# A change to a kernel

A Trainium2 kernel in Tile for eight cores. Each change is traced through the code before it is run; then its result is given, and at the end why.

## The inputs

From the reference program:

~~~python
D_MODEL = 1024
BATCH = 1
SEQ = 2048
DEPTH = 1
EXPAND = 2
D_INNER = EXPAND * D_MODEL
D_SB = D_INNER // 2
D_SSD = D_INNER - D_SB
SB_HEAD_DIM = 64
SB_HEADS = D_SB // SB_HEAD_DIM
SB_BLOCK = 128
SSD_HEAD_DIM = 64
SSD_HEADS = D_SSD // SSD_HEAD_DIM
SSD_GROUPS = 2
SSD_STATE = 128
SSD_CHUNK = 128
CONV_W = 4
CONV_DIM = D_SSD + 2 * SSD_GROUPS * SSD_STATE
D_IN_PROJ = 4 * D_SB + D_SSD + CONV_DIM + SSD_HEADS
EPS = 1e-6
kernel_name = "hymba_stickbreaking_ssd_layer"
_drawn_inputs = setup_float32
def setup_float32(seed: int = 0) -> dict:
    key = jax.random.key(0)
    ks = jax.random.split(key, 14)
    f32 = jnp.float32
    x = jax.random.normal(ks[0], (BATCH, SEQ, D_MODEL), f32)
    norm_w = 1.0 + 0.02 * jax.random.normal(ks[1], (DEPTH, D_MODEL), f32)
    w_in = jax.random.normal(ks[2], (DEPTH, D_MODEL, D_IN_PROJ), f32) * D_MODEL ** -0.5
    q_norm_w = 1.0 + 0.02 * jax.random.normal(ks[3], (DEPTH, SB_HEAD_DIM), f32)
    k_norm_w = 1.0 + 0.02 * jax.random.normal(ks[4], (DEPTH, SB_HEAD_DIM), f32)
    conv_w = jax.random.normal(ks[5], (DEPTH, CONV_W, CONV_DIM), f32) * CONV_W ** -0.5
    conv_b = 0.01 * jax.random.normal(ks[6], (DEPTH, CONV_DIM), f32)
    u = jax.random.uniform(ks[7], (DEPTH, SSD_HEADS), f32)
    dt0 = jnp.exp(u * (math.log(0.1) - math.log(0.001)) + math.log(0.001))
    dt_bias = dt0 + jnp.log(-jnp.expm1(-dt0))
    A_log = jnp.log(jax.random.uniform(ks[8], (DEPTH, SSD_HEADS), f32, minval=1.0, maxval=16.0))
    D_skip = 1.0 + 0.02 * jax.random.normal(ks[9], (DEPTH, SSD_HEADS), f32)
    sb_norm_w = 1.0 + 0.02 * jax.random.normal(ks[10], (DEPTH, D_SB), f32)
    ssd_norm_w = 1.0 + 0.02 * jax.random.normal(ks[11], (DEPTH, D_SSD), f32)
    w_out = jax.random.normal(ks[12], (DEPTH, D_INNER, D_MODEL), f32) * D_INNER ** -0.5
    return {"x": x, "norm_w": norm_w, "w_in": w_in, "q_norm_w": q_norm_w,
            "k_norm_w": k_norm_w, "conv_w": conv_w, "conv_b": conv_b,
            "dt_bias": dt_bias, "A_log": A_log, "D_skip": D_skip,
            "sb_norm_w": sb_norm_w, "ssd_norm_w": ssd_norm_w, "w_out": w_out}
def setup_float32(seed=0):
    import zlib
    import numpy as np
    out = dict(_drawn_inputs(seed))
    spreads = {}
    factors = {'q_norm_w': 8.0,
     'k_norm_w': 8.0,
     'conv_b': 7.279,
     'D_skip': 7.032,
     'sb_norm_w': 5.843,
     'ssd_norm_w': 5.686}
    for name, (base, spread) in spreads.items():
        noise = np.random.default_rng([zlib.crc32(name.encode()), seed]).standard_normal(out[name].shape)
        drawn = base * np.exp(spread * noise) if base else spread * noise
        out[name] = __import__('jax').numpy.asarray(drawn.astype(out[name].dtype))
    for name, factor in factors.items():
        out[name] = (out[name] * factor).astype(out[name].dtype)
    return out
def setup_inputs():
    return {k: jnp.asarray(v).astype(jnp.bfloat16) for k, v in setup_float32(0).items()}
~~~

## The kernel

This version passes the check below.

~~~python
from concourse import bass, mybir
F32 = mybir.dt.float32
BF = mybir.dt.bfloat16
AF = mybir.ActivationFunctionType
ALU = mybir.AluOpType
AX = mybir.AxisListType
EPS = 1e-6
NEG = -29952.0
def input_shard_spec():
    return {}
def hi16(ap):
    names = " ".join("abcd"[i] for i in range(len(ap.shape) - 2))
    v = ap.bitcast(BF)
    return v.rearrange(f"p {names} (f two) -> p {names} f two", two=2)[..., 1]
def kernel(tc, ins, outs):
    nc = tc.nc
    x, w_in, w_out, out = ins["x"], ins["w_in"], ins["w_out"], outs[0]
    PS = bass.MemoryType.PSUM
    groups = [list(range(8))]
    pid = nc.sync.partition_id()
    pid_act = nc.scalar.partition_id()
    from contextlib import ExitStack
    es = ExitStack()
    with es, nc.allow_non_contiguous_dma(reason="small parameter loads"):
        cst = es.enter_context(tc.tile_pool(name="cst", bufs=1))
        per = es.enter_context(tc.tile_pool(name="per", bufs=1))
        ps = es.enter_context(tc.tile_pool(name="ps", bufs=1, space=PS))
        spp = es.enter_context(tc.tile_pool(name="spp", bufs=1))
        lat = spp
        def k2(name, shape, dt=F32):
            return spp.tile(shape, dt, name=name, tag="k2", bufs=8)
        def mmt(name, dt=F32, tag="mm", bufs=2):
            return ps.tile([128, 512 if dt == F32 else 1024], dt, name=name, tag=tag, bufs=bufs)
        st = per.tile([128, 2, 2, 1024], BF, name="st", tag="st", bufs=1)
        xo = st[:, 0]
        nc.sync.dma_start(out=xo[:, 0, :], in_=x[0, bass.ds(pid * 128, 128), :])
        nc.scalar.dma_start(out=xo[:, 1, :], in_=x[0, bass.ds(pid_act * 128 + 1024, 128), :])
        xr = per.tile([128, 2, 1024], BF, name="xr")
        ident = cst.tile([128, 128], BF, name="ident")
        nc.gpsimd.memset(ident[:], 0.0)
        nc.gpsimd.affine_select(out=ident[:], in_=ident[:], compare_op=ALU.not_equal, fill=1.0, base=0, pattern=[[-1, 128]], channel_multiplier=1)
        mhalf = cst.tile([128, 8], F32, name="mhalf")
        nc.vector.memset(mhalf[:], -0.5)
        nw = cst.tile([128, 8], BF, name="nw")
        nc.sync.dma_start(out=nw[:], in_=ins["norm_w"][0, :].rearrange("(k p) -> p k", p=128))
        W1 = per.tile([128, 8, 386], BF, name="W1", tag="W1", bufs=1)
        W2 = per.tile([128, 8, 256], BF, name="W2", tag="W2", bufs=1)
        W3 = per.tile([128, 8, 384], BF, name="W3", tag="W3", bufs=1)
        grp = pid // 4
        def wload(dst, off):
            n = dst.shape[2]
            return nc.sync.dma_start(out=dst, in_=w_in[0, :, bass.ds(off, n)].rearrange("(k p) c -> p k c", p=128))
        for s in range(3):
            wload(W1[:, :, s * 128:(s + 1) * 128], pid * 128 + s * 1024)
        wload(W1[:, :, 384:386], pid * 2 + 6656)
        qkw = cst.tile([128, 2], BF, name="qkw")
        hp = cst.tile([128, 3, 2], BF, name="hp")
        cw = cst.tile([128, 3, 5], BF, name="cw")
        onw = cst.tile([128, 16], BF, name="onw")
        def rsq(dst, src, scale, n):
            nc.gpsimd.tensor_scalar(out=dst, in0=src, scalar1=scale, scalar2=EPS, op0=ALU.mult, op1=ALU.add)
            nc.gpsimd.tensor_tensor(out=dst, in0=dst, in1=mhalf[:, 0:n], op=ALU.pow)
        def late_loads(behind):
            ld = []
            for h in range(2):
                ld.append(nc.sync.dma_start(out=qkw[h * 64:h * 64 + 64, 0:1], in_=ins["q_norm_w"][0, :].rearrange("(p o) -> p o", o=1)))
                ld.append(nc.sync.dma_start(out=qkw[h * 64:h * 64 + 64, 1:2], in_=ins["k_norm_w"][0, :].rearrange("(p o) -> p o", o=1)))
            for i, nm in enumerate(("dt_bias", "A_log", "D_skip")):
                ld.append(nc.sync.dma_start(out=hp[:, i, :], in_=ins[nm][0:1, bass.ds(pid * 2, 2)].to_broadcast([128, 2])))
            ld.append(wload(W3[:, :, 0:128], pid * 128 + 5120))
            ld.append(wload(W3[:, :, 128:256], grp * 128 + 6144))
            ld.append(wload(W3[:, :, 256:384], grp * 128 + 6400))
            for i, off in enumerate((pid * 128, grp * 128 + 1024, grp * 128 + 1280)):
                ld.append(nc.sync.dma_start(out=cw[:, i, 0:4], in_=ins["conv_w"][0, :, bass.ds(off, 128)].rearrange("w p -> p w")))
                ld.append(nc.sync.dma_start(out=cw[:, i, 4:5], in_=ins["conv_b"][0, bass.ds(off, 128)].rearrange("(p o) -> p o", o=1)))
            for s in range(2):
                ld.append(wload(W2[:, :, s * 128:(s + 1) * 128], pid * 128 + (3 + s) * 1024))
            for Q in range(4):
                ld.append(nc.sync.dma_start(out=xr[64 * (Q % 2):64 * (Q % 2) + 64, Q // 2, :], in_=x[0, bass.ds(pid * 64 + Q * 512, 64), :]))
            ld.append(nc.sync.dma_start(out=onw[:, 0:8], in_=ins["sb_norm_w"][0, :].rearrange("(k p) -> p k", p=128)))
            ld.append(nc.sync.dma_start(out=onw[:, 8:16], in_=ins["ssd_norm_w"][0, :].rearrange("(k p) -> p k", p=128)))
            for i in ld:
                tc.add_manual_dep(i.ins, behind.ins.name, mybir.DependencyInfo(mybir.DependencyClass.Sync, mybir.DependencyReason.DATA), reason="behind the all-gather")
        hT = [per.tile([128, 8, 8, 128], BF, name=f"hT{p}", tag="big", bufs=2) for p in range(2)]
        hown = [st[:, 1, p, :].rearrange("p (k t) -> p k t", k=8) for p in range(2)]
        for p in range(2):
            ssx = cst.tile([128, 1], F32, name=f"ssx{p}")
            hn = k2("hn", [128, 1024], BF)
            nc.scalar.activation(hn[:], xo[:, p, :], AF.Square, accum_out=ssx[:])
            rx = cst.tile([128, 1], F32, name=f"rx{p}")
            rsq(rx[:], ssx[:], 1.0 / 1024, 1)
            nc.vector.tensor_scalar(out=hn[:], in0=xo[:, p, :], scalar1=rx[:], scalar2=None, op0=ALU.mult)
            tpp = mmt("tpx", BF)
            for k in range(8):
                nc.tensor.transpose(tpp[:, k * 128:(k + 1) * 128], hn[:, k * 128:(k + 1) * 128], ident[:])
            hw = nc.vector.tensor_tensor(out=hown[p], in0=tpp[:].rearrange("p (k t) -> p k t", k=8),
                                         in1=nw[:].unsqueeze(2).to_broadcast([128, 8, 128]), op=ALU.mult)
            with tc.collective(replica_groups=groups, shared_outs=[hT[p][:]], sems=1) as cc:
                (rs,) = cc.sems
                inc = cc.remote_dma_broadcast_einops(hT[p][:].rearrange("p r k t -> p r (k t)"), st[:, 1, p, :], remote_sem=rs, repeat="R p f -> S p R f")
                cc.wait_inc(rs, inc, acquire=[hT[p][:]])
        def h_tile(T, k):
            return hT[T // 8][:, T % 8, k, :]
        late_loads(hw)
        ones = cst.tile([128, 128], BF, name="ones")
        nc.vector.memset(ones[:], 1.0)
        nones = cst.tile([128, 128], BF, name="nones")
        nc.vector.memset(nones[:], -1.0)
        ntri = cst.tile([128, 128], BF, name="ntri")
        nc.gpsimd.affine_select(out=ntri[:], in_=nones[:], compare_op=ALU.is_gt, fill=0.0, base=0, pattern=[[-1, 128]], channel_multiplier=1)
        zero = cst.tile([128, 128], BF, name="zero")
        nc.vector.memset(zero[:], 0.0)
        sbmask = cst.tile([128, 128], BF, name="sbmask")
        nc.gpsimd.affine_select(out=sbmask[:], in_=zero[:], compare_op=ALU.is_gt, fill=NEG, base=0, pattern=[[1, 128]], channel_multiplier=-1)
        sdmask = cst.tile([128, 128], BF, name="sdmask")
        nc.gpsimd.affine_select(out=sdmask[:], in_=zero[:], compare_op=ALU.is_ge, fill=NEG, base=0, pattern=[[1, 128]], channel_multiplier=-1)
        onesf = cst.tile([128, 128], F32, name="onesf")
        nc.vector.memset(onesf[:], 1.0)
        triuf = cst.tile([128, 128], F32, name="triuf")
        nc.gpsimd.affine_select(out=triuf[:], in_=onesf[:], compare_op=ALU.is_ge, fill=0.0, base=0, pattern=[[1, 128]], channel_multiplier=-1)
        triu = cst.tile([128, 128], BF, name="triu")
        nc.vector.tensor_copy(triu[:], triuf[:])
        qz = [per.tile([128, 2048], BF, name=f"qz{h}") for h in range(2)]
        for h in range(2):
            nc.vector.memset(qz[h][64 - 64 * h:128 - 64 * h, :], 0.0)
        kT = per.tile([128, 2048], BF, name="kT")
        v = per.tile([128, 16, 128], BF, name="v")
        dtr = per.tile([128, 16, 2], F32, name="dtr")
        wqk = cst.tile([128, 1], F32, name="wqk")
        nc.vector.tensor_scalar(out=wqk[:], in0=qkw[:, 0:1], scalar1=qkw[:, 1:2], scalar2=0.125, op0=ALU.mult, op1=ALU.mult)
        def proj_qkv(T):
            acc = mmt("pqkv")
            for k in range(8):
                nc.tensor.matmul(acc[:, 0:386], lhsT=h_tile(T, k), rhs=W1[:, k, :], start=(k == 0), stop=(k == 7))
            rs_ = k2("raw", [128, 2, 4, 64])
            raw, sq = rs_[:, 0], rs_[:, 1]
            rf = raw.rearrange("p a b -> p (a b)")
            nc.scalar.copy(rf, acc[:, 0:256])
            nc.scalar.copy(v[:, T, :], acc[:, 256:384])
            nc.vector.tensor_tensor(out=dtr[:, T, :], in0=acc[:, 384:386], in1=hp[:, 0, :], op=ALU.add)
            nc.scalar.activation(sq.rearrange("p a b -> p (a b)"), rf, AF.Square)
            ss = cst.tile([128, 4], F32, name="ssq", tag="ssq", bufs=4)
            nc.vector.tensor_reduce(ss[:], sq, axis=AX.X, op=ALU.add)
            rq = cst.tile([128, 4], F32, name="rq", tag="rq", bufs=4)
            rsq(rq[:], ss[:], 1.0 / 64, 4)
            qn = spp.tile([128, 4, 64], BF, name="qn", tag="qn", bufs=3)
            nc.vector.tensor_tensor(out=qn[:], in0=raw, in1=rq[:].unsqueeze(2).to_broadcast([128, 4, 64]), op=ALU.mult)
            return qn
        def turn_qk(T, qn):
            tq = mmt("tq", BF, tag="tp", bufs=1)
            qf = qn[:].rearrange("p a b -> p (a b)")
            nc.tensor.transpose(tq[:, 0:128], qf[:, 0:128], ident[:])
            nc.tensor.transpose(tq[:, 128:256], qf[:, 128:256], ident[:])
            sl = slice(T * 128, T * 128 + 128)
            for h in range(2):
                hs = slice(64 * h, 64 * h + 64)
                nc.vector.tensor_scalar(out=qz[h][hs, sl], in0=tq[hs, 0:128], scalar1=wqk[hs, :], scalar2=None, op0=ALU.mult)
            nc.scalar.copy(kT[:, sl], tq[:, 128:256])
        xbc = [per.tile([128, 2048], BF, name=f"xbc{i}") for i in range(3)]
        cwf = cst.tile([128, 3, 5], F32, name="cwf")
        nc.vector.tensor_copy(cwf[:], cw[:])
        nc.vector.tensor_scalar(out=cwf[:, :, 4:5], in0=cwf[:, :, 4:5], scalar1=0.5, scalar2=None, op0=ALU.mult)
        dgs = {}
        U = {}
        def proj_xbc(i, q4):
            if q4 == 0:
                dgs[i] = spp.tile([128, 4, 128], BF, name="dg", tag="dg", bufs=2)
                for t in range(4):
                    nc.vector.tensor_scalar(out=dgs[i][:, t, :], in0=ident[:], scalar1=cwf[:, i, t:t + 1], scalar2=None, op0=ALU.mult)
            acc = mmt("pc")
            for k in range(8):
                nc.tensor.matmul(acc[:], lhsT=W3[:, k, i * 128:(i + 1) * 128], rhs=hT[q4 // 2][:, 4 * (q4 % 2):4 * (q4 % 2) + 4, k, :], start=(k == 0), stop=(k == 7))
            u = spp.tile([128, 516], BF, name="U", tag="U", bufs=3)
            if q4 == 0:
                nc.vector.memset(u[:, 0:3], 0.0)
            else:
                nc.vector.tensor_copy(u[:, 0:3], U[i, q4 - 1][:, 512:515])
            nc.scalar.copy(u[:, 3:515], acc[:])
            U[i, q4] = u
        def conv(i, q4):
            cv = mmt("cv")
            for t in range(4):
                nc.tensor.matmul(cv[:], lhsT=dgs[i][:, t, :], rhs=U[i, q4][:, t:t + 512], start=(t == 0), stop=(t == 3))
            nc.scalar.activation(xbc[i][:, 512 * q4:512 * q4 + 512], cv[:], AF.Identity, bias=cwf[:, i, 4:5], scale=0.5)
        zh = per.tile([128, 16, 256], BF, name="zh", tag="st", bufs=1)
        def proj_z(T):
            acc = mmt("pz")
            for k in range(8):
                nc.tensor.matmul(acc[:, 0:256], lhsT=h_tile(T, k), rhs=W2[:, k, :], start=(k == 0), stop=(k == 7))
            nc.vector.tensor_scalar(out=zh[:, T, :], in0=acc[:, 0:256], scalar1=0.5, scalar2=None, op0=ALU.mult)
        Et = {}
        def alloc_e(Q):
            if Q == 3:
                e3 = per.tile([128, 6, 2048], BF, name="e3", tag="e3", bufs=1)
            for J in range(Q + 1):
                for h in range(2):
                    if J == Q:
                        Et[Q, J, h] = per.tile([128, 1280], BF, name=f"E{Q}{J}{h}", tag="Ed", bufs=4)[:]
                    elif Q == 3:
                        Et[Q, J, h] = e3[:, 2 * J + h, :]
                    else:
                        Et[Q, J, h] = per.tile([128, 2048], BF, name=f"E{Q}{J}{h}", tag="Eo", bufs=4)[:]
        DOFF = [0, 512, 896, 1152]
        def evw(Q, J, h, b):
            if J == Q:
                return Et[Q, J, h][:, DOFF[b]:DOFF[b] + 512 - 128 * b], 128 * b
            return Et[Q, J, h][:, 512 * b:512 * b + 512], 0
        G = {}
        Yd = {}
        class Step:
            def __init__(self, u, Q, j1, h):
                self.u, self.Q, self.j1, self.h = u, Q, j1, h
                self.diag = j1 >= 4 * Q
                self.offs = [max(0, 128 * (j - 4 * Q)) for j in (j1, j1 - 1)]
            def first(self):
                S = spp.tile([128, 1024], F32, name="S", tag="S", bufs=4)
                self.z, self.S = [], []
                at = 0
                Q, h = self.Q, self.h
                for a in range(2):
                    j, off = self.j1 - a, self.offs[a]
                    n = 512 - off
                    z = mmt("z", tag=f"z{self.u % 2}", bufs=2)
                    nc.tensor.matmul(z[:, 0:n], lhsT=kT[:, j * 128:(j + 1) * 128], rhs=qz[h][:, Q * 512 + off:Q * 512 + 512], start=True, stop=True)
                    if self.diag:
                        nc.tensor.matmul(z[:, 0:128], lhsT=ident[:], rhs=sbmask[:], start=False, stop=True, skip_group_check=True)
                    nc.scalar.activation(S[:, at:at + n], z[:, 0:n], AF.Softplus)
                    self.z.append(z)
                    self.S.append(S[:, at:at + n])
                    at += n
                self.out = None
                self.Y = [None, self.S[0]]
                if self.diag:
                    last = self.j1 % 4 == 1
                    if last:
                        self.Y[0] = Yd[Q, h]
                        self.Y[1] = self.grow(Yd[Q, h], self.S[0])
                    if not last or Q > 0:
                        self.out = Yd[Q, h] = self.grow(self.Y[1], self.S[1])
                elif self.j1 > 1:
                    Y = k2("Y", [128, 512])
                    nc.gpsimd.tensor_tensor(out=Y[:], in0=self.S[0], in1=self.S[1], op=ALU.add)
                    self.out = Y[:]
            def grow(self, Y, S):
                n = S.shape[1]
                Y2 = k2("Y", [128, 512])
                nc.gpsimd.tensor_copy(Y2[:, 0:128], S[:, 0:128])
                nc.gpsimd.tensor_tensor(out=Y2[:, 128:n], in0=Y, in1=S[:, 128:n], op=ALU.add)
                return Y2[:, 0:n]
            def second(self):
                for a in range(2):
                    z, S, Y = self.z[a], self.S[a], self.Y[a]
                    n = S.shape[1]
                    nc.tensor.matmul(z[:, 0:n], lhsT=ntri[:], rhs=hi16(S), start=False, stop=True, skip_group_check=True)
                    if Y is not None:
                        nc.tensor.matmul(z[:, n - Y.shape[1]:n], lhsT=nones[:], rhs=hi16(Y), start=False, stop=True, skip_group_check=True)
                    j = self.j1 - a
                    nc.vector.tensor_tensor(out=evw(self.Q, j // 4, self.h, j % 4)[0], in0=z[:, 0:n], in1=S, op=ALU.subtract)
        def carry(Q, J, Ys):
            cs = mmt("cs", tag="cs", bufs=1)
            for h in range(2):
                for i in range(4):
                    nc.tensor.matmul(cs[:, h * 4 + i:h * 4 + i + 1], lhsT=hi16(Ys[h][:, i * 128:(i + 1) * 128]), rhs=ones[:, 0:1], start=True, stop=True)
            if J == 2 * Q:
                G[Q] = cst.tile([128, 6, 8], F32, name=f"R{Q}")
                nc.vector.tensor_copy(G[Q][:, J - 1, :], cs[:, 0:8])
            else:
                nc.vector.tensor_tensor(out=G[Q][:, J - 1, :], in0=cs[:, 0:8], in1=G[Q][:, J, :], op=ALU.add)
        def gates(Q):
            z4 = zh[:, 4 * Q:4 * Q + 4, :]
            th = k2("th", [128, 4, 256], BF)
            nc.scalar.activation(th[:], z4, AF.Tanh)
            nc.vector.scalar_tensor_tensor(out=z4, in0=th[:], scalar=1.0, in1=z4, op0=ALU.add, op1=ALU.mult)
        def silu_xbc(i, hf):
            xb = xbc[i][:, 1024 * hf:1024 * hf + 1024]
            th = k2("th", [128, 1024], BF)
            nc.scalar.activation(th[:], xb, AF.Tanh)
            nc.vector.scalar_tensor_tensor(out=xb, in0=th[:], scalar=1.0, in1=xb, op0=ALU.add, op1=ALU.mult)
        grecv = [[lat.tile([128, 8, 2, 64], BF, name=f"gr{i}{p}") for p in range(2)] for i in range(2)]
        def exchange(i, Q, gsend):
            dst = grecv[i][Q // 2][:, :, Q % 2, :]
            with tc.collective(replica_groups=groups, shared_outs=[dst], sems=1) as cc:
                (rs,) = cc.sems
                inc = cc.remote_dma_broadcast_einops(dst, gsend[:], remote_sem=rs, rearrange="R p S f -> S p R f")
                cc.wait_inc(rs, inc, acquire=[dst])
        def send4(i, g, Q):
            tp = mmt("tg", BF, tag="tp", bufs=1)
            for a in range(4):
                nc.tensor.transpose(tp[:, a * 128:(a + 1) * 128], g[:, a, :], ident[:])
            gsend = lat.tile([128, 8, 64], BF, name="gs", tag="gs", bufs=2)
            nc.vector.tensor_copy(gsend[:].rearrange("p a b -> p (a b)"), tp[:, 0:512])
            exchange(i, Q, gsend)
        oacc, Gq = {}, {}
        def exp_g(Q):
            if Q > 0:
                Gq[Q] = cst.tile([128, 6, 2, 4], F32, name=f"G{Q}")
                nc.scalar.activation(Gq[Q][:, 0:2 * Q].rearrange("p a b c -> p (a b c)"), G[Q][:, 0:2 * Q, :].rearrange("p a b -> p (a b)"), AF.Exp, scale=-1.0)
        def exp_e(Q, J, h):
            E = Et[Q, J, h]
            nc.scalar.activation(E, E, AF.Exp)
        def pv(Q, J, half):
            o = mmt("o")
            ov = o[:].rearrange("p (i h d) -> p i h d", i=4, h=2)
            for i in range(4):
                for h in range(2):
                    bs = [b for b in half if J < Q or b <= i]
                    for n, b in enumerate(bs):
                        e, off = evw(Q, J, h, b)
                        nc.tensor.matmul(ov[:, i, h, :], lhsT=e[:, i * 128 - off:i * 128 - off + 128], rhs=v[:, 4 * J + b, 64 * h:64 * h + 64],
                                         start=(n == 0), stop=(n == len(bs) - 1))
            if J == Q:
                oacc[Q] = lat.tile([128, 4, 2, 64], F32, name="oacc", tag="oacc", bufs=2)
                nc.vector.tensor_copy(oacc[Q][:], ov)
            else:
                acc = oacc[Q]
                tmp = k2("otmp", [128, 4, 2, 64])
                gb = Gq[Q][:, 2 * J + half[0] // 2, :, :].rearrange("p h i -> p i h").unsqueeze(3).to_broadcast([128, 4, 2, 64])
                nc.vector.tensor_tensor(out=tmp[:], in0=ov, in1=gb, op=ALU.mult)
                nc.gpsimd.tensor_tensor(out=acc[:], in0=acc[:], in1=tmp[:], op=ALU.add)
        def pv_list(Q):
            r = [(0.9, lambda: pv(Q, Q, (0, 1, 2, 3)))]
            for J in range(Q - 1, -1, -1):
                for half in ((2, 3), (0, 1)):
                    r.append((0.6, lambda J=J, half=half: pv(Q, J, half)))
            return r
        def attn_end(Q):
            g = lat.tile([128, 4, 128], BF, name="gsb", tag="g", bufs=2)
            nc.vector.tensor_tensor(out=g[:], in0=oacc[Q][:].rearrange("p i h d -> p i (h d)"), in1=zh[:, 4 * Q:4 * Q + 4, 0:128], op=ALU.mult)
            return lambda: send4(0, g, Q)
        dts = per.tile([128, 32], F32, name="dts")
        ab = cst.tile([128, 2], F32, name="ab")
        dtb = dts[:].rearrange("p (a b) -> p a b", b=2)
        dA = lat.tile([128, 16, 2], F32, name="dA")
        dAh = lat.tile([128, 32], BF, name="dAh")
        dAl = lat.tile([128, 32], BF, name="dAl")
        acs = lat.tile([128, 32], F32, name="acs")
        ea = lat.tile([128, 16, 2], F32, name="ea")
        de = lat.tile([128, 16, 2], F32, name="de")
        dec = lat.tile([128, 16, 2], F32, name="dec")
        diagD = cst.tile([128, 128], BF, name="diagD")
        state = lat.tile([128, 128], F32, name="state")
        fl = lambda t: t[:].rearrange("p a b -> p (a b)")
        def ssd_setup():
            nc.scalar.activation(ab[:], hp[:, 1, :], AF.Exp)
            nab = cst.tile([128, 2], F32, name="nab")
            nc.vector.tensor_scalar(out=nab[:], in0=ab[:], scalar1=-1.0, scalar2=None, op0=ALU.mult)
            nc.vector.tensor_tensor(out=dA[:], in0=dtb, in1=nab[:].unsqueeze(1).to_broadcast([128, 16, 2]), op=ALU.mult)
            nc.vector.tensor_copy(dAh[:], fl(dA))
            nc.vector.tensor_tensor(out=dAl[:], in0=fl(dA), in1=dAh[:], op=ALU.subtract)
            a1 = mmt("a1", tag="cs", bufs=1)
            nc.tensor.matmul(a1[:, 0:32], lhsT=triuf[:], rhs=fl(dA), start=True, stop=True)
            a2 = mmt("a2")
            nc.tensor.matmul(a2[:, 0:32], lhsT=onesf[:], rhs=fl(dA), start=True, stop=True)
            nc.vector.tensor_copy(acs[:], a1[:, 0:32])
            dd = lat.tile([128, 32], F32, name="dd")
            nc.vector.tensor_tensor(out=dd[:], in0=a2[:, 0:32], in1=acs[:], op=ALU.subtract)
            nc.scalar.activation(fl(de), dd[:], AF.Exp)
            nc.scalar.activation(fl(ea), acs[:], AF.Exp)
            nc.scalar.activation(fl(dec), a2[:, 0:32], AF.Exp)
            for h in range(2):
                hsl = slice(64 * h, 64 * h + 64)
                nc.vector.tensor_scalar(out=diagD[:, hsl], in0=ident[:, hsl], scalar1=hp[:, 2, h:h + 1], scalar2=None, op0=ALU.mult)
            nc.vector.memset(state[:], 0.0)
        Lt, wts, xds = {}, {}, {}
        La = [per.tile([128, 4, 2, 2, 128], BF, name=f"L{i}", tag=f"W{1 + 2 * i}", bufs=1) for i in range(0)]
        def ssd_seg(p2):
            c2 = 2 * p2
            if p2 % 4 == 0:
                La.append(per.tile([128, 4, 2, 2, 128], BF, name=f"L{p2 // 4}", tag=("W1", "W3")[p2 // 4], bufs=1))
            ar = mmt("ar")
            for a in range(4):
                ch = c2 * 2 + a
                sl = ar[:, a * 128:(a + 1) * 128]
                nc.tensor.matmul(sl, lhsT=dAh[:, ch:ch + 1].to_broadcast([128, 128]), rhs=triu[:], start=True, stop=False)
                nc.tensor.matmul(sl, lhsT=dAl[:, ch:ch + 1].to_broadcast([128, 128]), rhs=triu[:], start=False, stop=False)
                nc.tensor.matmul(sl, lhsT=ident[:], rhs=sdmask[:], start=False, stop=True)
            seg = k2("seg", [128, 4, 128])
            nc.vector.tensor_tensor(out=seg[:], in0=ar[:].rearrange("p (a t) -> p a t", a=4), in1=acs[:, c2 * 2:c2 * 2 + 4].unsqueeze(2).to_broadcast([128, 4, 128]), op=ALU.subtract)
            Lt[p2] = La[p2 // 4][:, p2 % 4], seg
        def ssd_exp(p2):
            L, seg = Lt[p2]
            nc.scalar.activation(L.rearrange("p c h t -> p (c h t)"), seg[:].rearrange("p a t -> p (a t)"), AF.Exp)
        def ssd_a(p2):
            cb = mmt("cb")
            for a in range(2):
                cs = slice((2 * p2 + a) * 128, (2 * p2 + a) * 128 + 128)
                nc.tensor.matmul(cb[:, a * 128:a * 128 + 128], lhsT=xbc[1][:, cs], rhs=xbc[2][:, cs], start=True, stop=True)
            wt = lat.tile([128, 2, 2, 128], BF, name="wt", tag="wt", bufs=2)
            nc.vector.tensor_tensor(out=wt[:], in0=cb[:, 0:256].rearrange("p (c t) -> p c t", c=2).unsqueeze(2).to_broadcast([128, 2, 2, 128]), in1=Lt[p2][0], op=ALU.mult)
            tp = mmt("tx", BF, tag="tp", bufs=1)
            for a in range(2):
                cs = slice((2 * p2 + a) * 128, (2 * p2 + a) * 128 + 128)
                nc.tensor.transpose(tp[:, a * 128:a * 128 + 128], xbc[0][:, cs], ident[:])
                nc.tensor.transpose(tp[:, 256 + a * 128:384 + a * 128], xbc[1][:, cs], ident[:])
            dt2 = dtb[:, 2 * p2:2 * p2 + 2, :].rearrange("p a b -> p (a b)").unsqueeze(2).to_broadcast([128, 4, 64])
            de2 = de[:, 2 * p2:2 * p2 + 2, :].rearrange("p a b -> p (a b)").unsqueeze(2).to_broadcast([128, 4, 64])
            xdt = lat.tile([128, 4, 64], BF, name="xdt", tag="xdt", bufs=2)
            nc.vector.tensor_tensor(out=xdt[:], in0=tp[:, 0:256].rearrange("p (h d) -> p h d", d=64), in1=dt2, op=ALU.mult)
            bt = lat.tile([128, 256], BF, name="bt", tag="bt", bufs=2)
            nc.scalar.copy(bt[:], tp[:, 256:512])
            xde = lat.tile([128, 4, 64], BF, name="xde", tag="xde", bufs=2)
            nc.gpsimd.tensor_tensor(out=xde[:], in0=xdt[:], in1=de2, op=ALU.mult)
            wts[p2] = wt, xdt, bt, xde
        gss = {}
        def ssd_b(p2):
            wt, xdt, bt, xde = wts[p2]
            yy = mmt("yy")
            yd, yo = yy[:, 0:256], yy[:, 256:512]
            for a in range(2):
                c = 2 * p2 + a
                cs = slice(c * 128, c * 128 + 128)
                y = yd[:, a * 128:a * 128 + 128]
                nc.tensor.matmul(y, lhsT=xbc[0][:, cs], rhs=diagD[:], start=True, stop=True)
                for h in range(2):
                    nc.tensor.matmul(y[:, 64 * h:64 * h + 64], lhsT=wt[:, a, h, :], rhs=xdt[:, 2 * a + h, :], start=False, stop=True, skip_group_check=True)
            st = mmt("st", tag="cs", bufs=1)
            for a in range(2):
                if 2 * p2 + a < 15:
                    nc.tensor.matmul(st[:, a * 128:a * 128 + 128], lhsT=bt[:, a * 128:a * 128 + 128], rhs=xde[:, 2 * a:2 * a + 2, :].rearrange("p h d -> p (h d)"), start=True, stop=True)
            for a in range(2):
                c = 2 * p2 + a
                stb = lat.tile([128, 128], BF, name="stb", tag="stb", bufs=4)
                nc.vector.tensor_copy(stb[:], state[:])
                cs = slice(c * 128, c * 128 + 128)
                nc.tensor.matmul(yo[:, a * 128:a * 128 + 128], lhsT=xbc[2][:, cs], rhs=stb[:], start=True, stop=True)
                if c < 15:
                    for h in range(2):
                        hsl = slice(64 * h, 64 * h + 64)
                        nc.vector.scalar_tensor_tensor(out=state[:, hsl], in0=state[:, hsl], scalar=dec[:, c, h:h + 1], in1=st[:, a * 128 + 64 * h:a * 128 + 64 * h + 64], op0=ALU.mult, op1=ALU.add)
            c2 = 2 * p2
            y1 = k2("y1", [128, 4, 64])
            y1f = y1[:].rearrange("p a d -> p (a d)")
            nc.vector.tensor_tensor(out=y1[:], in0=yo.rearrange("p (a d) -> p a d", d=64), in1=ea[:, c2:c2 + 2, :].rearrange("p a b -> p (a b)").unsqueeze(2).to_broadcast([128, 4, 64]), op=ALU.mult)
            nc.vector.tensor_tensor(out=y1f, in0=yd, in1=y1f, op=ALU.add)
            Q, half = divmod(p2, 2)
            if half == 0:
                gss[Q] = lat.tile([128, 4, 128], BF, name="gssd", tag="g", bufs=2)
            g = gss[Q][:, 2 * half:2 * half + 2, :]
            nc.vector.tensor_tensor(out=g, in0=y1f.rearrange("p (a b) -> p a b", a=2), in1=zh[:, c2:c2 + 2, 128:256], op=ALU.mult)
        wo = [None, None]
        def load_wo():
            for i in range(2):
                wo[i] = per.tile([128, 8, 1024], BF, name=f"wo{i}", tag="big", bufs=2)
            for m in (*range(8, 16), *range(8)):
                w = wo[m // 8][:, m % 8, :]
                nc.sync.dma_start(out=w, in_=w_out[0, m * 128:(m + 1) * 128, :])
        def scale_wo(i):
            for m in range(8):
                w = wo[i][:, m, :]
                nc.vector.tensor_scalar(out=w, in0=w, scalar1=onw[:, 8 * i + m:8 * i + m + 1], scalar2=None, op0=ALU.mult)
        def rnorm(i, p):
            sq = lat.tile([128, 8, 2, 64], BF, name="sqg", tag="sqg", bufs=1)
            nc.vector.tensor_tensor(out=sq[:], in0=grecv[i][p][:], in1=grecv[i][p][:], op=ALU.mult)
            sp = mmt("ssg", tag="cs", bufs=1)
            for s in range(8):
                nc.tensor.matmul(sp[:, 0:1], lhsT=sq[:, s, :, :], rhs=ones[:, 0:1], start=(s == 0), stop=(s == 7))
            ss = cst.tile([128, 1], F32, name=f"ss{i}{p}")
            nc.vector.tensor_copy(ss[:], sp[:, 0:1])
            r = cst.tile([128, 1], F32, name=f"r{i}{p}")
            rsq(r[:], ss[:], 1.0 / 1024, 1)
            return r
        def rnorm_q(Q):
            p, q = divmod(Q, 2)
            hs = slice(64 * q, 64 * q + 64)
            sq = lat.tile([128, 8, 64], BF, name="sqq", tag="sqg", bufs=1)
            nc.vector.tensor_tensor(out=sq[:], in0=grecv[0][p][:, :, q, :], in1=grecv[0][p][:, :, q, :], op=ALU.mult)
            sp = mmt("ssg", tag="cs", bufs=1)
            for s in range(8):
                nc.tensor.matmul(sp[hs, 0:1], lhsT=sq[:, s, :], rhs=ones[:, 0:1], start=(s == 0), stop=(s == 7))
            r = cst.tile([128, 1], F32, name=f"rq{Q}")
            nc.vector.tensor_copy(r[hs, :], sp[hs, 0:1])
            nc.gpsimd.tensor_scalar(out=r[hs, :], in0=r[hs, :], scalar1=1.0 / 1024, scalar2=EPS, op0=ALU.mult, op1=ALU.add)
            nc.gpsimd.tensor_tensor(out=r[hs, :], in0=r[hs, :], in1=mhalf[hs, 0:1], op=ALU.pow)
            return r
        def share(ob, Q0, nq, ns):
            q0 = Q0 % 2
            ofull = per.tile([128, 8, 1024], BF, name="ofull", tag="e3", bufs=1) if Q0 not in shared else shared[Q0]
            shared[Q0] = ofull
            P = slice(64 * q0, 64 * q0 + 64 * nq)
            dst = ofull[P, :, ns]
            with tc.collective(replica_groups=groups, shared_outs=[dst], sems=1) as cc:
                (rs,) = cc.sems
                inc = cc.remote_dma_broadcast_einops(dst, ob[P, ns], remote_sem=rs, repeat="R p f -> S p R f")
                cc.wait_inc(rs, inc, acquire=[dst])
            for q in range(nq):
                Q = Q0 + q
                hs = slice(64 * (q0 + q), 64 * (q0 + q) + 64)
                nc.sync.dma_start(out=out[0, Q * 512:Q * 512 + 512, ns].rearrange("(s t) d -> t s d", t=64), in_=ofull[hs, :, ns])
        shared = {}
        NS = [slice(0, 512), slice(512, 1024)]
        def half_ssd(p):
            r = rnorm(1, p)
            t = per.tile([128, 1024], F32, name=f"ot{p}", tag=f"W{3 - p}", bufs=1)
            for ns in NS:
                op = mmt("op", tag="mm", bufs=2)
                for s in range(8):
                    nc.tensor.matmul(op[:], lhsT=grecv[1][p][:, s, :, :], rhs=wo[1][:, s, ns], start=(s == 0), stop=(s == 7))
                nc.vector.scalar_tensor_tensor(out=t[:, ns], in0=op[:], scalar=r[:], in1=xr[:, p, ns], op0=ALU.mult, op1=ALU.add)
            return t
        def half_sb(p, t):
            r = rnorm(0, p)
            ob = obs[:, p, :]
            for ns in NS:
                op = mmt("op", tag="mm", bufs=2)
                for s in range(8):
                    nc.tensor.matmul(op[:], lhsT=grecv[0][p][:, s, :, :], rhs=wo[0][:, s, ns], start=(s == 0), stop=(s == 7))
                nc.vector.scalar_tensor_tensor(out=ob[:, ns], in0=op[:], scalar=r[:], in1=t[:, ns], op0=ALU.mult, op1=ALU.add)
            share(ob, 2 * p, 2, slice(0, 1024))
        def half_sb_q(Q, t, ob):
            p, q = divmod(Q, 2)
            hs = slice(64 * q, 64 * q + 64)
            r = rnorm_q(Q)
            for ns in NS:
                op = mmt("op", tag="mm", bufs=2)
                for s in range(8):
                    nc.tensor.matmul(op[hs, :], lhsT=grecv[0][p][:, s, q, :], rhs=wo[0][:, s, ns], start=(s == 0), stop=(s == 7))
                nc.vector.scalar_tensor_tensor(out=ob[hs, ns], in0=op[hs, :], scalar=r[hs, :], in1=t[hs, ns], op0=ALU.mult, op1=ALU.add)
                share(ob, Q, 1, ns)
        fill = []
        credit = [0.0]
        tq_wait, cv_wait = [], []
        def pull(budget):
            credit[0] += budget
            while fill and credit[0] > 0:
                c, f = fill.pop(0)
                f()
                credit[0] -= c
            credit[0] = min(credit[0], 0.0)
        def drain():
            while fill:
                fill.pop(0)[1]()
            credit[0] = 0.0
        def qkv_piece(T):
            tq_wait.append((T, proj_qkv(T)))
            if len(tq_wait) > 2:
                turn_qk(*tq_wait.pop(0))
        def turn_next():
            if tq_wait:
                turn_qk(*tq_wait.pop(0))
        def xbc_piece(i, q4):
            proj_xbc(i, q4)
            if cv_wait:
                fill.insert(0, (1.05, lambda c=cv_wait.pop(0): conv(*c)))
            cv_wait.append((i, q4))
        u0 = [0]
        STEP = 1.9
        def attend(Q):
            alloc_e(Q)
            steps = []
            for j1 in range(4 * Q + 3, 0, -2):
                for h in range(2):
                    steps.append(Step(u0[0], Q, j1, h))
                    u0[0] += 1
            steps[0].first()
            pend = None
            for u, sp in enumerate(steps):
                pull(STEP)
                if u + 1 < len(steps):
                    steps[u + 1].first()
                sp.second()
                if pend:
                    carry(*pend)
                    pend = None
                J = sp.j1 // 2
                if sp.h == 1 and 0 < J <= 2 * Q:
                    pend = (Q, J, [steps[u - 1].out, sp.out])
            if pend:
                carry(*pend)
        def exps(Q, J):
            for h in range(2):
                exp_e(Q, J, h)
                pull(1.15 if J == Q else 1.8)
        with tc.manual_schedule(engines={mybir.EngineType.PE, mybir.EngineType.Activation}):
            for T in range(10):
                qkv_piece(T)
            xb = [(i, q4) for i in range(3) for q4 in range(4)]
            for T in range(10, 16):
                fill.append((1.7, lambda T=T: qkv_piece(T)))
            xf = [(2.1, lambda c=c: xbc_piece(*c)) for c in xb]
            fill += [xf[0], (0.15, turn_next), xf[1], (0.15, turn_next)] + xf[2:]
            fill.append((1.05, lambda: conv(*cv_wait.pop(0))))
            fill += [(1.06, lambda T=T: proj_z(T)) for T in range(16)]
            attend(1)
            exp_g(1)
            exps(1, 1)
            exps(1, 0)
            while tq_wait:
                fill.pop(0)[1]()
            fill[0:0] = pv_list(1)
            nc.scalar.activation(dts[:], dtr[:].rearrange("p a b -> p (a b)"), AF.Softplus)
            attend(3)
            while len(fill) > 16:
                fill.pop(0)[1]()
            exp_g(3)
            exps(3, 3)
            for hf in range(2):
                for i in (1, 2, 0):
                    silu_xbc(i, hf)
                    pull(0.95)
            ssd_setup()
            pvs = pv_list(3)
            fill[0:0] = pvs[0:1]
            for J in (2, 1, 0):
                for p2 in range((2 - J) * 3, min(8, (2 - J) * 3 + 3)):
                    ssd_seg(p2)
                exps(3, J)
                for p2 in range((2 - J) * 3, min(8, (2 - J) * 3 + 3)):
                    ssd_exp(p2)
                    pull(0.5)
                fill[0:0] = pvs[5 - 2 * J:7 - 2 * J]
            for Q in (1, 3):
                drain()
                gates(Q)
            for Q in (0, 2):
                gates(Q)
            load_wo()
            ends = {}
            fill.append((0.0, lambda: ends.update({1: attn_end(1)})))
            fill.append((0.0, lambda: ends.update({3: attn_end(3)})))
            for p2 in range(8):
                fill.append((0.55, lambda p2=p2: ssd_a(p2)))
                if p2 == 1:
                    fill.append((0.3, lambda: ends[1]()))
                if p2 == 2:
                    fill.append((0.3, lambda: ends[3]()))
                if p2 > 0:
                    fill.append((0.75, lambda p2=p2: ssd_b(p2 - 1)))
                    if p2 > 1 and p2 % 2 == 1:
                        fill.append((0.3, lambda p2=p2: send4(1, gss[p2 // 2 - 1], p2 // 2 - 1)))
            fill.append((0.75, lambda: ssd_b(7)))
            fill.append((0.0, lambda: scale_wo(1)))
            fill.append((0.0, lambda: scale_wo(0)))
            attend(2)
            drain()
            send4(1, gss[3], 3)
            exp_g(2)
            ts = {}
            fill.append((4.5, lambda: ts.update({0: half_ssd(0)})))
            pvs = pv_list(2)
            exps(2, 2)
            fill[0:0] = pvs[0:1]
            exps(2, 1)
            fill += pvs[1:3]
            exps(2, 0)
            fill += pvs[3:5]
            fill.append((4.5, lambda: ts.update({1: half_ssd(1)})))
            drain()
            obs = per.tile([128, 2, 1024], BF, name="obs", tag="W1", bufs=1)
            ends[2] = attn_end(2)
            fill.append((0.3, lambda: ends[2]()))
            fill.append((4.5, lambda: half_sb_q(1, ts[0], obs[:, 0, :])))
            attend(0)
            exps(0, 0)
            drain()
            pv(0, 0, (0, 1, 2, 3))
            attn_end(0)()
            half_sb(1, ts[1])
            half_sb_q(0, ts[0], obs[:, 0, :])
~~~

## The check

Each version is built for the chip and then run in the instruction-level simulator with its race detector on. The run must end, and the outputs must be finite and agree with the reference within bounds. A version can fail by a data race, a semaphore race, a deadlock, NaN or inf, wrong values, a read of memory that it has not written, or a refusal by the build. The simulator fills memory that was never written with NaN and refuses most reads of bytes that still belong to an earlier tile. Tile gives a tile its slot at its first write; tiles of one tag take their slots in the order in which the code first writes them, while other ready work may be reordered; a deadlock over slots is found when the kernel is built.

## Change 1, to the kernel above

~~~diff
--- before.py
+++ after.py
@@ -386,7 +386,9 @@
                 cs = slice((2 * p2 + a) * 128, (2 * p2 + a) * 128 + 128)
                 nc.tensor.matmul(cb[:, a * 128:a * 128 + 128], lhsT=xbc[1][:, cs], rhs=xbc[2][:, cs], start=True, stop=True)
             wt = lat.tile([128, 2, 2, 128], BF, name="wt", tag="wt", bufs=2)
-            nc.vector.tensor_tensor(out=wt[:], in0=cb[:, 0:256].rearrange("p (c t) -> p c t", c=2).unsqueeze(2).to_broadcast([128, 2, 2, 128]), in1=Lt[p2][0], op=ALU.mult)
+            cbs = lat.tile([128, 2, 128], BF, name="cbs", tag="cbs", bufs=2)
+            nc.scalar.copy(cbs[:].rearrange("p c t -> p (c t)"), cb[:, 0:256])
+            nc.vector.tensor_tensor(out=wt[:], in0=cbs[:].unsqueeze(2).to_broadcast([128, 2, 2, 128]), in1=Lt[p2][0], op=ALU.mult)
             tp = mmt("tx", BF, tag="tp", bufs=1)
             for a in range(2):
                 cs = slice((2 * p2 + a) * 128, (2 * p2 + a) * 128 + 128)
@@ -420,7 +422,7 @@
             for a in range(2):
                 c = 2 * p2 + a
                 stb = lat.tile([128, 128], BF, name="stb", tag="stb", bufs=4)
-                nc.vector.tensor_copy(stb[:], state[:])
+                nc.scalar.copy(stb[:], state[:])
                 cs = slice(c * 128, c * 128 + 128)
                 nc.tensor.matmul(yo[:, a * 128:a * 128 + 128], lhsT=xbc[2][:, cs], rhs=stb[:], start=True, stop=True)
                 if c < 15:
@@ -436,20 +438,21 @@
             if half == 0:
                 gss[Q] = lat.tile([128, 4, 128], BF, name="gssd", tag="g", bufs=2)
             g = gss[Q][:, 2 * half:2 * half + 2, :]
-            nc.vector.tensor_tensor(out=g, in0=y1f.rearrange("p (a b) -> p a b", a=2), in1=zh[:, c2:c2 + 2, 128:256], op=ALU.mult)
+            nc.gpsimd.tensor_tensor(out=g, in0=y1f.rearrange("p (a b) -> p a b", a=2), in1=zh[:, c2:c2 + 2, 128:256], op=ALU.mult)
         wo = [None, None]
+        onwf = cst.tile([128, 16], F32, name="onwf")
+        nc.vector.tensor_copy(onwf[:], onw[:])
         def load_wo():
             for i in range(2):
                 wo[i] = per.tile([128, 8, 1024], BF, name=f"wo{i}", tag="big", bufs=2)
             for m in (*range(8, 16), *range(8)):
                 w = wo[m // 8][:, m % 8, :]
                 nc.sync.dma_start(out=w, in_=w_out[0, m * 128:(m + 1) * 128, :])
-        def scale_wo(i):
-            for m in range(8):
-                w = wo[i][:, m, :]
-                nc.vector.tensor_scalar(out=w, in0=w, scalar1=onw[:, 8 * i + m:8 * i + m + 1], scalar2=None, op0=ALU.mult)
+        def scale_wo(m):
+            w = wo[m // 8][:, m % 8, :]
+            nc.scalar.activation(w, w, AF.Copy, scale=onwf[:, m:m + 1])
         def rnorm(i, p):
-            sq = lat.tile([128, 8, 2, 64], BF, name="sqg", tag="sqg", bufs=1)
+            sq = k2("sqg", [128, 8, 2, 64], BF)
             nc.vector.tensor_tensor(out=sq[:], in0=grecv[i][p][:], in1=grecv[i][p][:], op=ALU.mult)
             sp = mmt("ssg", tag="cs", bufs=1)
             for s in range(8):
@@ -462,7 +465,7 @@
         def rnorm_q(Q):
             p, q = divmod(Q, 2)
             hs = slice(64 * q, 64 * q + 64)
-            sq = lat.tile([128, 8, 64], BF, name="sqq", tag="sqg", bufs=1)
+            sq = k2("sqq", [128, 8, 64], BF)
             nc.vector.tensor_tensor(out=sq[:], in0=grecv[0][p][:, :, q, :], in1=grecv[0][p][:, :, q, :], op=ALU.mult)
             sp = mmt("ssg", tag="cs", bufs=1)
             for s in range(8):
@@ -571,88 +574,106 @@
                 exp_e(Q, J, h)
                 pull(1.15 if J == Q else 1.8)
         with tc.manual_schedule(engines={mybir.EngineType.PE, mybir.EngineType.Activation}):
-            for T in range(10):
+            def turns(T1):
+                while tq_wait and tq_wait[0][0] <= T1:
+                    turn_next()
+            def do(c, f):
+                fill.append((c, f))
+            for T in range(6):
                 qkv_piece(T)
-            xb = [(i, q4) for i in range(3) for q4 in range(4)]
-            for T in range(10, 16):
-                fill.append((1.7, lambda T=T: qkv_piece(T)))
-            xf = [(2.1, lambda c=c: xbc_piece(*c)) for c in xb]
-            fill += [xf[0], (0.15, turn_next), xf[1], (0.15, turn_next)] + xf[2:]
+            for T in range(6, 10):
+                do(1.7, lambda T=T: qkv_piece(T))
+            attend(0)
+            drain()
+            for T in range(10, 14):
+                qkv_piece(T)
+            turns(11)
+            for T in range(14, 16):
+                do(1.7, lambda T=T: qkv_piece(T))
+            for T in range(16):
+                do(1.06, lambda T=T: proj_z(T))
+                if T in (1, 3):
+                    do(0.15, turn_next)
+            attend(2)
+            drain()
+            nc.scalar.activation(dts[:], dtr[:].rearrange("p a b -> p (a b)"), AF.Softplus)
+            for i in range(3):
+                for q4 in range(4):
+                    do(2.1, lambda c=(i, q4): xbc_piece(*c))
             fill.append((1.05, lambda: conv(*cv_wait.pop(0))))
-            fill += [(1.06, lambda T=T: proj_z(T)) for T in range(16)]
+            exps(0, 0)
+            exp_g(2)
+            for J in (2, 1, 0):
+                exps(2, J)
+            for Q in range(4):
+                gates(Q)
+                pull(0.95)
+            ends = {}
+            tail = [(0.9, lambda: pv(0, 0, (0, 1, 2, 3)))] + pv_list(2)
+            tail.append((0.0, lambda: ends.update({0: attn_end(0), 2: attn_end(2)})))
+            rest = fill[:]
+            del fill[:]
+            while rest or tail:
+                if rest:
+                    fill.append(rest.pop(0))
+                if tail:
+                    fill.append(tail.pop(0))
+            do(0.3, lambda: ends[0]())
+            do(0.3, lambda: ends[2]())
+            attend(3)
+            drain()
+            load_wo()
+            for i in (1, 2, 0):
+                silu_xbc(i, 0)
+            ssd_setup()
+            for p2 in range(4):
+                ssd_seg(p2)
+            exp_g(3)
+            pvs = pv_list(3)
+            exps(3, 3)
+            for p2 in range(4):
+                ssd_exp(p2)
+            for i in (1, 2, 0):
+                silu_xbc(i, 1)
+            for p2 in range(4, 8):
+                ssd_seg(p2)
+            do(*pvs.pop(0))
+            for p2 in range(4):
+                do(0.55, lambda p2=p2: ssd_a(p2))
+                if p2 > 0:
+                    do(0.75, lambda p2=p2: ssd_b(p2 - 1))
+            for J in (2, 1, 0):
+                exps(3, J)
+                if J == 2:
+                    for p2 in range(4, 8):
+                        ssd_exp(p2)
+                fill[0:0] = [pvs.pop(0), pvs.pop(0)]
+            do(0.0, lambda: ends.update({3: attn_end(3)}))
+            for p2 in range(4, 8):
+                do(0.55, lambda p2=p2: ssd_a(p2))
+                do(0.75, lambda p2=p2: ssd_b(p2 - 1))
+                if p2 == 4:
+                    do(0.3, lambda: ends[3]())
+                if p2 % 2 == 1:
+                    do(0.3, lambda p2=p2: send4(1, gss[p2 // 2 - 2], p2 // 2 - 2))
+                for m in range(4 * (p2 - 4), 4 * (p2 - 4) + 4):
+                    do(0.0, lambda m=(m + 8) % 16: scale_wo(m))
+            do(0.75, lambda: ssd_b(7))
+            do(0.3, lambda: send4(1, gss[2], 2))
+            do(0.3, lambda: send4(1, gss[3], 3))
+            ts = {}
+            do(4.5, lambda: ts.update({0: half_ssd(0)}))
             attend(1)
             exp_g(1)
+            pvs = pv_list(1)
             exps(1, 1)
+            fill.insert(0, pvs.pop(0))
             exps(1, 0)
-            while tq_wait:
-                fill.pop(0)[1]()
-            fill[0:0] = pv_list(1)
-            nc.scalar.activation(dts[:], dtr[:].rearrange("p a b -> p (a b)"), AF.Softplus)
-            attend(3)
-            while len(fill) > 16:
-                fill.pop(0)[1]()
-            exp_g(3)
-            exps(3, 3)
-            for hf in range(2):
-                for i in (1, 2, 0):
-                    silu_xbc(i, hf)
-                    pull(0.95)
-            ssd_setup()
-            pvs = pv_list(3)
-            fill[0:0] = pvs[0:1]
-            for J in (2, 1, 0):
-                for p2 in range((2 - J) * 3, min(8, (2 - J) * 3 + 3)):
-                    ssd_seg(p2)
-                exps(3, J)
-                for p2 in range((2 - J) * 3, min(8, (2 - J) * 3 + 3)):
-                    ssd_exp(p2)
-                    pull(0.5)
-                fill[0:0] = pvs[5 - 2 * J:7 - 2 * J]
-            for Q in (1, 3):
-                drain()
-                gates(Q)
-            for Q in (0, 2):
-                gates(Q)
-            load_wo()
-            ends = {}
-            fill.append((0.0, lambda: ends.update({1: attn_end(1)})))
-            fill.append((0.0, lambda: ends.update({3: attn_end(3)})))
-            for p2 in range(8):
-                fill.append((0.55, lambda p2=p2: ssd_a(p2)))
-                if p2 == 1:
-                    fill.append((0.3, lambda: ends[1]()))
-                if p2 == 2:
-                    fill.append((0.3, lambda: ends[3]()))
-                if p2 > 0:
-                    fill.append((0.75, lambda p2=p2: ssd_b(p2 - 1)))
-                    if p2 > 1 and p2 % 2 == 1:
-                        fill.append((0.3, lambda p2=p2: send4(1, gss[p2 // 2 - 1], p2 // 2 - 1)))
-            fill.append((0.75, lambda: ssd_b(7)))
-            fill.append((0.0, lambda: scale_wo(1)))
-            fill.append((0.0, lambda: scale_wo(0)))
-            attend(2)
+            fill[0:0] = pvs
             drain()
-            send4(1, gss[3], 3)
-            exp_g(2)
-            ts = {}
-            fill.append((4.5, lambda: ts.update({0: half_ssd(0)})))
-            pvs = pv_list(2)
-            exps(2, 2)
-            fill[0:0] = pvs[0:1]
-            exps(2, 1)
-            fill += pvs[1:3]
-            exps(2, 0)
-            fill += pvs[3:5]
-            fill.append((4.5, lambda: ts.update({1: half_ssd(1)})))
-            drain()
+            attn_end(1)()
+            ts[1] = half_ssd(1)
             obs = per.tile([128, 2, 1024], BF, name="obs", tag="W1", bufs=1)
-            ends[2] = attn_end(2)
-            fill.append((0.3, lambda: ends[2]()))
-            fill.append((4.5, lambda: half_sb_q(1, ts[0], obs[:, 0, :])))
-            attend(0)
-            exps(0, 0)
-            drain()
-            pv(0, 0, (0, 1, 2, 3))
-            attn_end(0)()
             half_sb(1, ts[1])
             half_sb_q(0, ts[0], obs[:, 0, :])
+            half_sb_q(1, ts[0], obs[:, 0, :])
~~~

### Trace

1. The diff, hunk by hunk.
 - `ssd_a`: new SBUF tile `cbs` (tag "cbs", bufs 2, bf16 [128,2,128]); ACT copies `cb[:, 0:256]` to it; the multiply into `wt` reads `cbs`.
 - `ssd_b`: the `stb` copy of `state` moves to ACT; the write of `g` moves to GpSimd.
 - `onwf`, an fp32 copy of `onw`; `scale_wo(m)` becomes one ACT activation per 1024 columns.
 - `rnorm`, `rnorm_q`: `sq` moves from tag "sqg" to "k2" (bufs 8).
 - Schedule: query blocks run 0, 2, 3, 1 instead of 1, 3, 2, 0. The fill lists, gates, sends and final halves are reordered. This touches tags Ed, Eo, e3, g, k2, W1, W2, W3 and big.

2. Operands. `nc.scalar.copy(cbs..., cb[:, 0:256])` reads PSUM and writes SBUF, which the Trainium skill allows ScalarE. `nc.gpsimd.tensor_tensor(out=g, in0=y1f..., in1=zh...)` has all three operands in SBUF: `y1` is a "k2" tile of `spp`, and `zh` is in `per`. GpSimd's lack of a PSUM port is therefore not met. `activation(w, w, AF.Copy, scale=onwf[:, m:m + 1])` uses a per-partition [128,1] scale, which the Trainium skill's ScalarE page permits. It runs in place with identical input and output patterns.

3. Does `scale_wo` keep its index? The old code used `onw[:, 8 * i + m]` on `wo[i][:, m]`. The new one takes m in 0..15 with `wo[m // 8][:, m % 8, :]` and column m, which is the same pairing. `(m + 8) % 16` visits 8..15 and then 0..7, all queued before `half_ssd(0)`. `onwf` is written from `onw` after `late_loads` has traced its loads. Both close.

4. Space. Tag "sqg" gives back 2048 B. "cbs" adds 2 × 512 B and `onwf` 64 B, so growth is negative. The "k2" tile `sqg` is 8·2·64·2 = 2048 B, equal to the existing `raw` size.

5. Are q and k turned before each block? `qkv_piece` keeps two waiting. After T=5, tiles 0..3 are turned, which is what `attend(0)` needs. After T=13, 0..11 are turned, which covers `attend(2)`. Fill pieces 14 and 15 turn 12 and 13, and the two `turn_next` turn 14 and 15 before the drain. `attend(3)` has 0..15. Closed.

6. Tag Ed (bufs 4), order E000, E001, E220, E221, E330, E331, E110, E111. E330 needs E000 freed by `pv(0,0)`. In `attend(3)`, step 0's `pull` takes xbc_piece(0,0) if it was not already taken. `pv(0, 0, ...)` is the first tail item, interleaved as second in `fill`. Question: does a z bank block PE before `pv(0,0)`? Step 0 uses one parity and step 1 the other, so step 2 is the first to need step 0's banks. Even at the slowest, `pv(0,0)` is pulled at u=1, before `steps[2].first()`. It frees both E00 tiles, so this closes. Eo holds exactly four tiles for Q=2, all read before `attend(1)`.

7. k2 (bufs 8): segs 0..3 are held until `ssd_exp(0..3)`, with an empty fill during `exps(3, 3)`. Segs 4..7 are held through `exps(3, 2)`, leaving four slots for `y1`. The chain drains. W1 goes W1, L0, obs; W3 goes W3, L1, ot0; each predecessor's last read is queued earlier.

8. Tag "g" (bufs 2) is shared by `gsb` in `attn_end` and `gssd` in `ssd_b`. First, blocks 0 and 2: `ends.update({0: attn_end(0), 2: attn_end(2)})` takes both slots. `ends[0]()` and `ends[2]()` follow, and both are emitted by the end of the drain after `attend(3)`, before any `ssd_b`. Both slots become free.

9. Next come the SSD pieces. The fill before `exps(3, 2)` is pv(3,3), a0, a1, b0, a2, b1, a3, b2. The two pulls of 1.8 emit:
 - first pull: pv(3,3) .9, a0 .55, a1 .55, credit −.2;
 - second pull, from 1.6: b0, a2, b1, credit −.45.
 
 b0 has `half == 0`, so gss[0] takes one g slot; b1 fills its second half. After pv(3,2) twice, `exps(3, 1)` emits a3 and then b2. b2 has Q, half = 1, 0, so gss[1] takes the other slot. Whatever the pull timing, b2 precedes anything appended after it, unless drained in the same order.

10. Question: who frees gss[0] or gss[1]? Only `send4(1, gss[...], ...)` reads them, through the PE transposes `nc.tensor.transpose(tp[...], g[:, a, :], ident[:])`. In the new loop `if p2 % 2 == 1: do(0.3, lambda p2=p2: send4(1, gss[p2 // 2 - 2], p2 // 2 - 2))`. At p2=5 the index is 0; at p2=7 it is 1. gss[2] and gss[3] follow the loop. No send for SSD occurs at p2=4 or before.

11. What comes between? After the J loop, `do(0.0, lambda: ends.update({3: attn_end(3)}))` allocates gsb for Q=3, the third live tile on tag "g". The queue then is a4, b3, `ends[3]()` at p2=4, then a5, b4, `send4(1, gss[0], 0)` at p2=5. So `ends[3]()` puts four PE transposes of gsb3 ahead of the transposes of gss[0].

12. Test the cycle.
 - gsb3's first write is the Vector multiply in `attn_end(3)`. It waits for a g slot.
 - The slots belong to gss[0] (last reader: PE, p2=5) and gss[1] (last reader: PE, p2=7).
 - PE is in `tc.manual_schedule(engines={PE, Activation})`, so its traced order is kept, and the gsb3 transposes must go before those of gss[0].
 - The gsb3 transposes wait for gsb3's write.
 
 Could gsb3 get a slot before gss[1]? Tiles of one tag are first written in code order, and gss[1]'s first write in b2 precedes `attn_end(3)`. Could gss[0] be still unallocated? It precedes too. Could freedom to reorder Vector or GpSimd help? The edge that cannot move is on PE. The cycle is write(gsb3) → transposes of gsb3 → transposes of gss[0] → release of a slot → write(gsb3).

13. Check against the former order: gsb1 and gsb3 were held, and gss[0] in `ssd_b(0)` came after `ends[1]()`. gss[1] in `ssd_b(2)` came after `ends[3]()`, and the send of gss[0] was queued before `ssd_b(4)`. At most two tiles were needed at once, so the method agrees with the version that passes.

14. Remaining places. The final halves share `ofull` on tag e3 with keys 2, 0, 1, one after the other. `obs[:, 0, :]` receives rows 0..63 and 64..127 separately. `attn_end(1)` comes after all gss sends. Nothing fails earlier there.

15. Weighing. The operands, indices, space and the other tags close. The cycle on tag "g" holds on every schedule, because PE order is fixed and `bufs=2` is full with gss[0] and gss[1]. A deadlock over slots is found at build, ahead of any value or race. The forecast is a deadlock at `attn_end(3)` / `ends[3]()`.

Verdict before the run: it deadlocks (chance of passing: 3 in 100).

### Result

The version deadlocked.

~~~text
concourse.bass_interp.DeadlockException: Deadlock detected!
Tile gsb_2365 (needed by I-2366, InstTensorTensor from kernel.py::328) is waiting for a slot of tag 'g' of pool 'spp' (bufs=2); all of that tag's slots are held by gssd_2134, gssd_2265.
If the tiles on a line above must be live at the same time, raise bufs= for their tag or give some of them another tag.
Core 0, ins I-2427, InstMatmult from kernel.py::289 deadlocked waiting for instruction I-2366, InstTensorTensor from kernel.py::328 to complete in instruction I-2427
Core 0, ins I-2428, InstMatmult from kernel.py::289 deadlocked waiting for instruction I-2366, InstTensorTensor from kernel.py::328 to complete in instruction I-2428
Core 0, ins I-2428, InstMatmult from kernel.py::289 deadlocked waiting for instruction I-2427, InstMatmult from kernel.py::289 to start in instruction I-2428
Core 0, ins I-2429, InstMatmult from kernel.py::289 deadlocked waiting for instruction I-2427, InstMatmult from kernel.py::289 to start in instruction I-2429
Core 0, ins I-2430, InstMatmult from kernel.py::289 deadlocked waiting for instruction I-2428, I
~~~

## Trying a fix

Step 12 found this cycle: gsb_2365 is block 3's `gsb`, and gssd_2134 and gssd_2265 are gss[0] and gss[1]. I-2427 waits on PE for I-2366. The repair is to send gss[0] before `attn_end(3)` and each later gss before its slot is needed again, without a third slot.

~~~diff
--- before.py
+++ after.py
@@ -649,4 +649,5 @@
                         ssd_exp(p2)
                 fill[0:0] = [pvs.pop(0), pvs.pop(0)]
+            do(0.3, lambda: send4(1, gss[0], 0))
             do(0.0, lambda: ends.update({3: attn_end(3)}))
             for p2 in range(4, 8):
@@ -656,9 +657,8 @@
                     do(0.3, lambda: ends[3]())
                 if p2 % 2 == 1:
-                    do(0.3, lambda p2=p2: send4(1, gss[p2 // 2 - 2], p2 // 2 - 2))
+                    do(0.3, lambda p2=p2: send4(1, gss[p2 // 2 - 1], p2 // 2 - 1))
                 for m in range(4 * (p2 - 4), 4 * (p2 - 4) + 4):
                     do(0.0, lambda m=(m + 8) % 16: scale_wo(m))
             do(0.75, lambda: ssd_b(7))
-            do(0.3, lambda: send4(1, gss[2], 2))
             do(0.3, lambda: send4(1, gss[3], 3))
             ts = {}
~~~

The gss[0] send follows b0 and b1, so gsb3 takes its slot and leaves before b4 writes gss[2]. The gss[1] send follows b3 and precedes b6, which writes gss[3]; gss[2] is sent after b5. At most two g tiles are live and space does not change. The earlier exchange touches its own part of `grecv`. The remaining risk is a second fault, hidden so far, in the reordered final halves or the ACT scaling. Chance of passing: 84 in 100.

The patched version passed the check.

The run confirms that the patched order builds and passes the whole check; it was not run on a chip. The patch cures the fault for the check. It gives up the later places of the sends of gss[0], gss[1] and gss[2], and keeps the rest of the change. The diff's two hunks were run only together. By the code, `bufs=3` at both tiles of tag "g" would also serve, for 1024 B more; that was not run.

## Why change 1 failed

The rule that decides comes from the code and the stated slot rules: a tile's slot returns after its last read, and under `manual_schedule` PE cannot take a later read before an earlier one that still waits. Before the change, `attn_end(3)` came before every `ssd_b`, and `ends[3]()` had read its tile before `ssd_b(2)` asked for a slot for `gss[1]`.

On a chip. The build stops while the instructions are being ordered, so no program exists and nothing reaches a chip.

The trace in hindsight. The forecast was right. Steps 9 to 12 decided it: the queue order, whatever the credits, puts both SSD tiles ahead of block 3's, and PE's fixed order does the rest. Recounted, the credits of step 9 (-0.2, then -0.45) and the 2048 B of step 4 hold. The stop did not settle all of the doubts closed in steps 5 to 7 and 14; the patched version ran past them and passed, with tag `g` still at two slots.

To carry over. When work is reordered on an engine whose traced order is fixed, list for each shared tag the tiles first written before a new one, and check that enough of their last reads on that engine precede the new tile's own reads there.
